# Reordering of the start-up loads, the first RMS statistic, the MLA head transposes and the expert-row gathers

A Trainium2 kernel in raw Bass, reviewed for correctness before it was run.

## The reference

~~~python
import math
import jax, jax.numpy as jnp
from jax import lax
import numpy as np
D_MODEL = 1024
BATCH = 1
SEQ = 512
DEPTH = 1
CHUNK = 64
EPS = 1e-6
NEG = -1e30
SWA_HEADS = 8
SWA_KV_HEADS = 2
SWA_HEAD_DIM = 64
SWA_WINDOW = 128
SWA_WINDOW_CHUNKS = SWA_WINDOW // CHUNK
MLA_HEADS = 8
MLA_Q_RANK = 256
MLA_KV_RANK = 128
MLA_NOPE_DIM = 64
MLA_ROPE_DIM = 32
MLA_V_DIM = 64
MLA_Q_BLOCK = 128
ROPE_THETA = 10000.0
SWA_Q_COLS = SWA_HEADS * SWA_HEAD_DIM
SWA_KV_COLS = SWA_KV_HEADS * SWA_HEAD_DIM
IN_COLS = SWA_Q_COLS + 2 * SWA_KV_COLS + MLA_Q_RANK + MLA_KV_RANK + MLA_ROPE_DIM
D_MIX = SWA_HEADS * SWA_HEAD_DIM + MLA_HEADS * MLA_V_DIM
PEER_HEADS = 8
PEER_N_KEYS = 128
PEER_N_EXPERTS = PEER_N_KEYS * PEER_N_KEYS
PEER_KEY_DIM = 128
PEER_TOPK = 16
PEER_TOKEN_BLOCK = 128
kernel_name = "hybrid_swa_mla_peer_adaln_block"
def rms_norm(x, g):
    xf = x.astype(jnp.float32)
    y = xf * lax.rsqrt(jnp.mean(xf * xf, axis=-1, keepdims=True) + EPS)
    return (y * g.astype(jnp.float32)).astype(x.dtype)
def rope(x, positions):
    d = x.shape[-1]
    freqs = ROPE_THETA ** (-jnp.arange(0, d, 2, dtype=jnp.float32) / d)
    ang = positions.astype(jnp.float32)[..., None] * freqs
    cos = jnp.cos(ang)[:, :, None, :]
    sin = jnp.sin(ang)[:, :, None, :]
    xf = x.astype(jnp.float32)
    x1, x2 = xf[..., : d // 2], xf[..., d // 2:]
    return jnp.concatenate([x1 * cos - x2 * sin, x1 * sin + x2 * cos], axis=-1).astype(x.dtype)
def alibi_slopes(n_heads):
    return jnp.exp2(-8.0 * jnp.arange(1, n_heads + 1, dtype=jnp.float32) / n_heads)
def swa_mixer(q, k, v, positions, q_norm, k_norm, sinks):
    B, S = q.shape[0], q.shape[1]
    NC = S // CHUNK
    G = SWA_HEADS // SWA_KV_HEADS
    W = SWA_WINDOW_CHUNKS
    q = rms_norm(q, q_norm).astype(jnp.float32) * (SWA_HEAD_DIM ** -0.5)
    k = rms_norm(k, k_norm).astype(jnp.float32)
    qc = q.reshape(B, NC, CHUNK, SWA_KV_HEADS, G, SWA_HEAD_DIM)
    def band(t):
        tc = t.reshape((B, NC, CHUNK) + t.shape[2:])
        pad = [(0, 0), (W - 1, 0)] + [(0, 0)] * (tc.ndim - 2)
        tp = jnp.pad(tc, pad)
        return jnp.concatenate([tp[:, j:j + NC] for j in range(W)], axis=2)
    kb = band(k)
    vb = band(v.astype(jnp.float32))
    pb = band(positions)
    scores = jnp.einsum('bcqkgd,bcskd->bckgqs', qc, kb)
    pq = positions.reshape(B, NC, CHUNK)
    dist = jnp.abs(pq[..., :, None] - pb[..., None, :]).astype(jnp.float32)
    slopes = alibi_slopes(SWA_HEADS).reshape(SWA_KV_HEADS, G)
    scores = scores - slopes[None, None, :, :, None, None] * dist[:, :, None, None]
    key_chunk = jnp.arange(NC)[:, None] - (W - 1) + jnp.arange(W * CHUNK)[None, :] // CHUNK
    valid = key_chunk >= 0
    scores = jnp.where(valid[None, :, None, None, None, :], scores, NEG)
    sink = sinks.astype(jnp.float32).reshape(SWA_KV_HEADS, G)[None, None, :, :, None, None]
    m = jnp.maximum(jnp.max(scores, axis=-1, keepdims=True), sink)
    p = jnp.exp(scores - m)
    denom = jnp.sum(p, axis=-1, keepdims=True) + jnp.exp(sink - m)
    o = jnp.einsum('bckgqs,bcskd->bcqkgd', p / denom, vb)
    return o.reshape(B, S, SWA_HEADS * SWA_HEAD_DIM)
def mla_mixer(c_q, c_kv, k_rope, positions, q_a_norm, kv_a_norm, w_uq, w_ukv, q_norm, k_norm):
    B, S = c_q.shape[0], c_q.shape[1]
    H = MLA_HEADS
    q = (rms_norm(c_q, q_a_norm) @ w_uq).reshape(B, S, H, MLA_NOPE_DIM + MLA_ROPE_DIM)
    q = jnp.concatenate([q[..., :MLA_NOPE_DIM], rope(q[..., MLA_NOPE_DIM:], positions)], axis=-1)
    kv = (rms_norm(c_kv, kv_a_norm) @ w_ukv).reshape(B, S, H, MLA_NOPE_DIM + MLA_V_DIM)
    k_nope, v = kv[..., :MLA_NOPE_DIM], kv[..., MLA_NOPE_DIM:]
    kr = rope(k_rope[:, :, None, :], positions)
    k = jnp.concatenate([k_nope, jnp.broadcast_to(kr, (B, S, H, MLA_ROPE_DIM))], axis=-1)
    q = rms_norm(q, q_norm).astype(jnp.float32) * ((MLA_NOPE_DIM + MLA_ROPE_DIM) ** -0.5)
    k = rms_norm(k, k_norm).astype(jnp.float32)
    v = v.astype(jnp.float32)
    outs = []
    for i in range(S // MLA_Q_BLOCK):
        start, end = i * MLA_Q_BLOCK, (i + 1) * MLA_Q_BLOCK
        s = jnp.einsum('bqhd,bkhd->bhqk', q[:, start:end], k[:, :end])
        q_chunk = (start + jnp.arange(MLA_Q_BLOCK)) // CHUNK
        k_chunk = jnp.arange(end) // CHUNK
        s = jnp.where(k_chunk[None, :] <= q_chunk[:, None], s, NEG)
        p = jax.nn.softmax(s, axis=-1)
        outs.append(jnp.einsum('bhqk,bkhd->bqhd', p, v[:, :end]))
    return jnp.concatenate(outs, axis=1).reshape(B, S, H * MLA_V_DIM)
def peer_ffn(h, w_query, sub_keys, u_table, v_table):
    B, S, D = h.shape
    T = B * S
    K = PEER_TOPK
    xt = h.reshape(T, D)
    q = (xt @ w_query).reshape(T, PEER_HEADS, 2, PEER_KEY_DIM // 2).astype(jnp.float32)
    s = jnp.einsum('thpd,hpnd->thpn', q, sub_keys.astype(jnp.float32))
    s_top, i_top = lax.top_k(s, K)
    cand = (s_top[:, :, 0, :, None] + s_top[:, :, 1, None, :]).reshape(T, PEER_HEADS, K * K)
    best, bi = lax.top_k(cand, K)
    ia, ib = bi // K, bi % K
    e = (jnp.take_along_axis(i_top[:, :, 0], ia, axis=-1) * PEER_N_KEYS
         + jnp.take_along_axis(i_top[:, :, 1], ib, axis=-1))
    g = jax.nn.softmax(best, axis=-1).astype(h.dtype)
    def block_fn(args):
        xb, eb, gb = args
        a = jax.nn.gelu(jnp.einsum('tkd,td->tk', u_table[eb], xb), approximate=False)
        return jnp.einsum('tk,tkd->td', gb * a, v_table[eb])
    nb = T // PEER_TOKEN_BLOCK
    y = lax.map(block_fn, (xt.reshape(nb, PEER_TOKEN_BLOCK, D),
                           e.reshape(nb, PEER_TOKEN_BLOCK, PEER_HEADS * K),
                           g.reshape(nb, PEER_TOKEN_BLOCK, PEER_HEADS * K)))
    return y.reshape(B, S, D)
def hybrid_layer(x, c, positions, w_ada, b_ada, norm1_g, norm2_g, w_in,
                 swa_q_norm, swa_k_norm, swa_sinks, mla_q_a_norm, mla_kv_a_norm,
                 mla_w_uq, mla_w_ukv, mla_q_norm, mla_k_norm, w_out,
                 peer_w_query, peer_sub_keys, peer_u, peer_v):
    B, S, D = x.shape
    ada = c @ w_ada + b_ada
    shift1, scale1, gate1, shift2, scale2, gate2 = [t[:, None, :] for t in jnp.split(ada, 6, axis=-1)]
    h = rms_norm(x, norm1_g) * (1.0 + scale1) + shift1
    z = h @ w_in
    o0 = SWA_Q_COLS
    o1 = o0 + SWA_KV_COLS
    o2 = o1 + SWA_KV_COLS
    o3 = o2 + MLA_Q_RANK
    o4 = o3 + MLA_KV_RANK
    q_a = z[..., :o0].reshape(B, S, SWA_HEADS, SWA_HEAD_DIM)
    k_a = z[..., o0:o1].reshape(B, S, SWA_KV_HEADS, SWA_HEAD_DIM)
    v_a = z[..., o1:o2].reshape(B, S, SWA_KV_HEADS, SWA_HEAD_DIM)
    out_a = swa_mixer(q_a, k_a, v_a, positions, swa_q_norm, swa_k_norm, swa_sinks)
    out_b = mla_mixer(z[..., o2:o3], z[..., o3:o4], z[..., o4:], positions,
                      mla_q_a_norm, mla_kv_a_norm, mla_w_uq, mla_w_ukv, mla_q_norm, mla_k_norm)
    mix = jnp.concatenate([out_a, out_b], axis=-1).astype(x.dtype) @ w_out
    x = x + gate1 * mix
    h2 = rms_norm(x, norm2_g) * (1.0 + scale2) + shift2
    x = x + gate2 * peer_ffn(h2, peer_w_query, peer_sub_keys, peer_u, peer_v)
    return x
def setup_inputs(seed: int = 0) -> dict:
    key = jax.random.key(seed)
    ks = jax.random.split(key, 24)
    f32 = jnp.float32
    L = DEPTH
    def nrm(k, shape, scale):
        return jax.random.normal(k, shape, f32) * scale
    def gain(k, shape):
        return 1.0 + 0.05 * jax.random.normal(k, shape, f32)
    x = jax.random.normal(ks[0], (BATCH, SEQ, D_MODEL), f32)
    c = jax.random.normal(ks[1], (BATCH, D_MODEL), f32)
    positions = (jnp.arange(SEQ, dtype=jnp.int32)[None, :]
                 + jax.random.randint(ks[2], (BATCH, 1), 0, 1024, dtype=jnp.int32))
    return {
        'x': x,
        'c': c,
        'positions': positions,
        'w_ada': nrm(ks[3], (L, D_MODEL, 6 * D_MODEL), 0.5 * D_MODEL ** -0.5),
        'b_ada': nrm(ks[4], (L, 6 * D_MODEL), 0.02),
        'norm1_g': gain(ks[5], (L, D_MODEL)),
        'norm2_g': gain(ks[6], (L, D_MODEL)),
        'w_in': nrm(ks[7], (L, D_MODEL, IN_COLS), D_MODEL ** -0.5),
        'swa_q_norm': gain(ks[8], (L, SWA_HEAD_DIM)),
        'swa_k_norm': gain(ks[9], (L, SWA_HEAD_DIM)),
        'swa_sinks': nrm(ks[10], (L, SWA_HEADS), 1.0),
        'mla_q_a_norm': gain(ks[11], (L, MLA_Q_RANK)),
        'mla_kv_a_norm': gain(ks[12], (L, MLA_KV_RANK)),
        'mla_w_uq': nrm(ks[13], (L, MLA_Q_RANK, MLA_HEADS * (MLA_NOPE_DIM + MLA_ROPE_DIM)), MLA_Q_RANK ** -0.5),
        'mla_w_ukv': nrm(ks[14], (L, MLA_KV_RANK, MLA_HEADS * (MLA_NOPE_DIM + MLA_V_DIM)), MLA_KV_RANK ** -0.5),
        'mla_q_norm': gain(ks[15], (L, MLA_NOPE_DIM + MLA_ROPE_DIM)),
        'mla_k_norm': gain(ks[16], (L, MLA_NOPE_DIM + MLA_ROPE_DIM)),
        'w_out': nrm(ks[17], (L, D_MIX, D_MODEL), D_MIX ** -0.5),
        'peer_w_query': nrm(ks[18], (L, D_MODEL, PEER_HEADS * PEER_KEY_DIM), D_MODEL ** -0.5),
        'peer_sub_keys': nrm(ks[19], (L, PEER_HEADS, 2, PEER_N_KEYS, PEER_KEY_DIM // 2), (PEER_KEY_DIM // 2) ** -0.5),
        'peer_u': nrm(ks[20], (L, PEER_N_EXPERTS, D_MODEL), D_MODEL ** -0.5),
        'peer_v': nrm(ks[21], (L, PEER_N_EXPERTS, D_MODEL), PEER_HEADS ** -0.5),
    }
def reference(x, c, positions, w_ada, b_ada, norm1_g, norm2_g, w_in,
              swa_q_norm, swa_k_norm, swa_sinks, mla_q_a_norm, mla_kv_a_norm,
              mla_w_uq, mla_w_ukv, mla_q_norm, mla_k_norm, w_out,
              peer_w_query, peer_sub_keys, peer_u, peer_v):
    for l in range(DEPTH):
        x = hybrid_layer(x, c, positions, w_ada[l], b_ada[l], norm1_g[l], norm2_g[l], w_in[l],
                         swa_q_norm[l], swa_k_norm[l], swa_sinks[l], mla_q_a_norm[l], mla_kv_a_norm[l],
                         mla_w_uq[l], mla_w_ukv[l], mla_q_norm[l], mla_k_norm[l], w_out[l],
                         peer_w_query[l], peer_sub_keys[l], peer_u[l], peer_v[l])
    return x
_drawn_inputs = setup_inputs
def setup_inputs(seed=0):
    import zlib
    import numpy as np
    out = dict(_drawn_inputs(seed))
    spreads = {}
    factors = {'norm1_g': 4.591,
     'swa_q_norm': 6.842,
     'swa_k_norm': 7.026,
     'mla_q_a_norm': 8.0,
     'mla_kv_a_norm': 4.289,
     'mla_q_norm': 8.0,
     'mla_k_norm': 8.0,
     'norm2_g': 5.47}
    for name, (base, spread) in spreads.items():
        noise = np.random.default_rng([zlib.crc32(name.encode()), seed]).standard_normal(out[name].shape)
        drawn = base * np.exp(spread * noise) if base else spread * noise
        out[name] = __import__('jax').numpy.asarray(drawn.astype(out[name].dtype))
    for name, factor in factors.items():
        out[name] = (out[name] * factor).astype(out[name].dtype)
    return out
~~~

## The kernel before

This version passed the check below.

Parts that the change does not touch are left out, as marked.

~~~python
import concourse.bass as bass
from concourse import mybir
from concourse.alu_op_type import AluOpType as ALU
from contextlib import ExitStack
F32 = mybir.dt.float32
F32R = mybir.dt.float32r
I32 = mybir.dt.int32
U32 = mybir.dt.uint32
ACT = mybir.ActivationFunctionType
X = mybir.AxisListType.X
P = 128
D = 1024
T = 512
KD = D // P
TT = T // P
EPS = 1e-6
NEG = -1e30
SH, SKV, SD = 8, 2, 64
SG = SH // SKV
MH, NOPE, ROPE, VD = 8, 64, 32, 64
QK = NOPE + ROPE
QRANK, KVRANK = 256, 128
IN_COLS = SH * SD + 2 * SKV * SD + QRANK + KVRANK + ROPE
Z_K = SH * SD
Z_V = Z_K + SKV * SD
Z_CQ = Z_V + SKV * SD
Z_CKV = Z_CQ + QRANK
Z_KR = Z_CKV + KVRANK
ROPE_THETA = 10000.0
PH, NK, KTOP, PD = 8, 128, 16, 64
NT = NK
HB = 4
CH = 512
DOT_BANKS = (7, 0)
TORD = (3, 0, 1, 2)
ND = TT - 1
XT = 32
XR = P // XT
TD = ND * P - XT
SLOTS = PH * KTOP
SU = SLOTS + SLOTS // XR
S0, SEARCH, BUILD, GP, GB = 11, 17, P // (2 * HB), 16, 4
NROWS = 7
NC = KTOP // 2 * (KTOP + 1)
MASKED = 1e33
PW = 260
PI2_A, PI2_B, PI2_C = 6.28125, 0.0019350051879882812, 3.019916050e-07
ROUND = 12582912.0
def slope(h):
    return 2.0 ** (-8.0 * (h + 1) / SH)
def build(nc, xT, c, positions, position_cols, w_ada, b_ada, norm1_g, norm2_g, w_in, swa_q_norm, swa_k_norm,
# ... lines 52 to 54 left out
    with ctx:
        def sem(name):
            return ctx.enter_context(nc.semaphore(name))
        BASE = 16512
        END = 229344
# ... lines 60 to 135 left out
        (wS, E, Ef, E2, wg, aa, cc, spread), at_t = region(at_t, [
            ("wS", [P, P], F32), ("E", [P, SLOTS], U32), ("Ef", [P, SLOTS], F32), ("E2", [P, SU - SLOTS], U32),
            ("wg", [P, SU], F32), ("aa", [P, SU], F32), ("cc", [P, SU], F32), ("spread", [P, XT], F32)])
        at_c = max(at_t, at_a)
        at4 = at_c
# ... lines 141 to 155 left out
        (y_tok,), at5 = region(at5, [("y_tok", [P, D], F32)])
        assert at5 <= at_t - 2 * SLOTS * 4 - 4 * (3 * SU + 2 * XT)
        ps = ctx.enter_context(nc.psum_tensor("ps", [P, 8, 512], F32))
        ada_ps = ps[:, 7, 0:6 * KD]
        abf = ps[:, 1, 0:2 * SLOTS].rearrange("p (a h k) -> p a h k", a=2, h=PH)
        gates = nc.dram_tensor("gates", (ND - 1, P, NT, P), F32).ap()
        gelus = nc.dram_tensor("gelus", (NT, P, TD), F32).ap()
        x1 = nc.dram_tensor("x1", (P, KD, T), F32).ap()
        more = nc.dram_tensor("more", (2, XT, SLOTS), F32).ap()
        keys = nc.dram_tensor("keys", (TT, P, 2 * PH * NK), F32).ap()
        x_in = sem("x_in")
        c_in = sem("c_in")
        small_in = sem("small_in")
        up_in = sem("up_in")
        chunk_in = [sem(f"chunk_in{i}") for i in range(6)]
        chunk_used = [sem(f"chunk_used{i}") for i in range(6)]
        acc_done = sem("acc_done")
        const = sem("const")
        sq1 = sem("sq1")
        sq1_sum = sem("sq1_sum")
        ms1 = sem("ms1")
        eps_ready = sem("eps_ready")
        sd1 = sem("sd1")
        ada_done = sem("ada_done")
        ada_read = sem("ada_read")
        ada_row = sem("ada_row")
        ada_row_sb = sem("ada_row_sb")
        shift_ready = sem("shift_ready")
        half_done = sem("half_done")
# ... lines 185 to 205 left out
        m_sd = sem("m_sd")
        m_ready = sem("m_ready")
        mt_ps = sem("mt_ps")
        mt_sb = sem("mt_sb")
        ang_ready = sem("ang_ready")
        trig_ready = sem("trig_ready")
# ... lines 212 to 287 left out
        for kind, j, at in (("ada", 2, 0), ("ada", 3, 1), ("ada", 0, 3), ("ada", 1, 4), ("in", 1, 2), ("in", 2, 0), ("in", 0, 1),
                            ("ada", 4, 3), ("ada", 5, 4), ("ada", 8, 3), ("ada", 9, 4), ("out", 0, 2), ("out", 1, 0),
                            ("ada", 6, 5), ("ada", 7, 5), ("query", 0, 2), ("query", 1, 0), ("ada", 10, 5), ("ada", 11, 5)):
            place[kind, j] = len(chunks)
            chunks.append((kind, weights_of[kind], j, min(CH, weights_of[kind].shape[1] - j * CH)))
            slot.append((at, uses[at]))
            uses[at] += 1
        ada_order = [j for kind, _, j, _ in chunks if kind == "ada"]
        direct = [ada_order[1], ada_order[3]]
        prepared = [j for j in ada_order if j not in direct]
        def acc(j):
            return (accs_late if j in (6, 7, 10, 11) else accs)[:, prepared.index(j) % 2, :]
        def ada_at(col):
            return ps[:, 3, col:col + 1] if col < KD else ada_ps[:, col:col + 1]
        def row_ps(j):
            return ps[0:1, 4 + direct.index(j), :]
        def row_cols(j):
            return CH if j == direct[0] else CH // 2
        def ada_rows(j):
            at = T * (1 + direct.index(j))
            return pb[:].rearrange("p a j k -> p (a j k)")[0:1, at:at + CH]
        def chunk(n):
            at = slot[n][0]
            return ring[at][:] if at < 3 else spare[at - 3]
        NSMALL = 11
        units = [("s", b, None, g) for b in range(TT) for g in range(SG)] + \
                [("m", b, h, 0) for b in range(TT) for h in range(MH)]
        NU = len(units)
        NSU = TT * SG
        LATE = 5
        def score_bank(u, half):
            return (0, 1, 2, 7)[2 * (u % 2) + half]
        def heads_of(kind):
            return 2 if kind == "s" else 1
# ... lines 322 to 335 left out
        def z_bank(q):
            return q % 6 if q < 2 * TT else 6
        build_at = {p: S0 + (p - 1) * (SEARCH + BUILD) + SEARCH for p in range(1, TT)}
        search_at = {p: build_at[p] - SEARCH for p in range(1, TT)}
        search_at[0] = 0
# ... lines 341 to 343 left out
        FILL, PAUSES, LAST = {1: 9, 2: 10, 3: 10}, 15, NT - 4
        def products(i):
            return 3 if i % 4 == 3 else 2
        row_step = []
        for p in range(1, TT):
            row_step += [search_at[p] + 2 + j * PAUSES // FILL[p] for j in range(FILL[p])]
            row_step += [build_at[p] + i for i in range(steps_of[p]) for _ in range(products(i))]
        assert len(row_step) >= SLOTS
        sums_at = [j * LAST // SU for j in range(SU)]
        more_at = tail_at + 2 + (SU - SLOTS) // 2
        row_step = row_step[:SLOTS] + [tail_at + 2 + j // 2 for j in range(SU - SLOTS)] + \
            [NT + n for n in sums_at]
        assert len(row_step) == 2 * SU
        own_low = [tail_at + 4 + 3 * j for j in range(5)]
        def low_done(m):
            mine = sum(o <= m for o in own_low)
            return (own_lo, mine) if m in own_low else (u_lo, m + 1 - mine)
        D_LAST = tuple(range(KD // 2, KD)) + tuple(range(KD // 2))
# ... lines 362 to 366 left out
        NGROUPS = 2 * sum(steps_of.values())
# ... lines 368 to 375 left out
        def _(sp):
# ... lines 377 to 425 left out
            for m in range(3, NT + 2):
# ... lines 427 to 439 left out
                if m == build_at[TT - 1] + 8:
                    sp.wait_ge(more_out, 32)
                    sp.dma_start(E2[:].bitcast(F32), more[0].rearrange("t (r k) -> (t r) k", r=XR)).then_inc(more_in, 16)
                    sp.dma_start(wg[:, SLOTS:SU], more[1].rearrange("t (r k) -> (t r) k", r=XR)).then_inc(more_in, 16)
                if m == tail_at + 4:
                    sp.wait_ge(oh_used, NGROUPS + 2)
# ... lines 446 to 453 left out
            sp.wait_ge(x1_out, 16)
            sp.wait_ge(row_used, 2 * SU - 5)
            sp.dma_start(res[:, KD // 2:KD, :], x1[:, KD // 2:KD, :]).then_inc(x1_in[0], 16)
            sp.wait_ge(row_used, 2 * SU)
            sp.dma_start(res[:, 0:KD // 2, :], x1[:, 0:KD // 2, :]).then_inc(x1_in[1], 16)
            for i, d in enumerate(D_LAST):
# ... lines 460 to 463 left out
        def _(pool):
            nc.gpsimd.memset(eps[:], EPS).then_inc(eps_ready, 1)
            nc.gpsimd.memset(ones[:], 1.0).then_inc(const, 1)
            nc.gpsimd.iota(iota[:], pattern=[[1, P]], base=0, channel_multiplier=0,
                           allow_small_or_imprecise_dtypes=True).then_inc(const, 1)
            nc.gpsimd.memset(ident[:], 0.0).then_inc(pool_step, 1)
            pool.wait_ge(pool_step, 1)
            nc.gpsimd.affine_select(out=ident[:], in_=ident[:], compare_op=ALU.not_equal, fill=1.0, base=0,
                                    pattern=[[-1, P]], channel_multiplier=1).then_inc(const, 1)
            def sum_squares(out, squares, ready, done, count):
                for k in range(1, count):
                    pool.wait_ge(ready, k + 1)
                    if k > 1:
                        pool.wait_ge(done, k - 1)
                    nc.gpsimd.tensor_tensor(out, squares[:, 0, :] if k == 1 else out, squares[:, k, :], ALU.add).then_inc(done, 1)
            sum_squares(rstd1, hT, sq1, sq1_sum, KD)
            for tt in range(TT):
                mk = heads(tt)[:, MH:2 * MH, :]
                if tt < TT - 1:
                    pool.wait_ge(up_sb, 2 * tt + 2)
                nc.gpsimd.tensor_copy(mk[:, :, NOPE:QK],
                                      z[:, tt, Z_KR:Z_KR + ROPE].unsqueeze(1).to_broadcast([P, MH, ROPE]))
                pool.wait_ge(up_sb, 2 * tt + 2)
                nc.gpsimd.tensor_copy(mk[:, :, 0:NOPE],
                                      kvm[:, tt, :].rearrange("p (h c) -> p h c", h=MH)[:, :, 0:NOPE]).then_inc(m_built, 1)
            sum_squares(rstd2[:], h2T, sq2, sq2_sum, KD - 1)
            def low_u(m):
                pool.wait_ge(t_hi, m + 1)
                nc.gpsimd.tensor_tensor(lo[m % 3][:], raw[m % 3][:], hi[m % 3][:].bitcast(F32), ALU.subtract).then_inc(u_lo, 1)
            def gather(g):
                if g == 0:
                    pool.wait_ge(e_ready, 1)
                    pool.wait_ge(x_tok_ready, 1)
                    pool.wait_ge(x1_out, 16)
                if g >= NROWS:
                    pool.wait_ge(row_used, g - NROWS + 1)
                if g == SLOTS:
                    pool.wait_ge(more_in, 32)
                table, slot_ = (u_rows, g) if g < SU else (v_rows, g - SU)
                at = E[:, slot_:slot_ + 1] if slot_ < SLOTS else E2[:, slot_ - SLOTS:slot_ - SLOTS + 1]
                nc.gpsimd.indirect_dma_start(rows[g % NROWS], None, table,
                                             bass.IndirectOffsetOnAxis(ap=at, axis=0)).then_inc(row_in[g % NROWS], 16)
            g = 0
            for m in range(NT):
                if m not in own_low:
                    low_u(m)
                most = g + (1 if m < build_at[1] else 3)
                while g < min(2 * SU, most) and (row_step[g - NROWS] <= m - 2 if g >= NROWS else m >= S0 + 3 + g):
                    gather(g)
                    g += 1
            while g < 2 * SU:
                gather(g)
                g += 1
        @block.scalar
        def _(act):
            steps = [0]
            def settled(ins):
                steps[0] += 1
                ins.then_inc(act_step, 1)
                act.wait_ge(act_step, steps[0])
            act.sem_inc(gelu_done, 1)
            act.sem_inc(g_sb, 2)
            for b in range(2):
                act.sem_inc(a_out[b], 16)
            act.dma_start(b_cols[:], b_ada).then_inc(small_in, 16)
            act.dma_start(g1[:], norm1_g).then_inc(small_in, 16)
            act.dma_start(g2[:], norm2_g).then_inc(small_in, 16)
            act.dma_start(posq[:], position_cols).then_inc(small_in, 16)
            act.dma_start(g_swa[:, 0, :], swa_q_norm.partition_broadcast(P)).then_inc(small_in, 16)
            act.dma_start(g_swa[:, SH, :], swa_k_norm.partition_broadcast(P)).then_inc(small_in, 16)
            act.dma_start(g_cq[:], mla_q_a_norm.partition_broadcast(P)).then_inc(small_in, 16)
            act.dma_start(g_ckv[:], mla_kv_a_norm.partition_broadcast(P)).then_inc(small_in, 16)
            act.dma_start(g_mla[0:QK, :], mla_norms).then_inc(small_in, 16)
            act.dma_start(sinks[:], swa_sinks.partition_broadcast(P)).then_inc(small_in, 16)
            act.dma_start(posk_i, positions.partition_broadcast(P)).then_inc(small_in, 16)
            act.wait_ge(eps_ready, 1)
            nc.scalar.activation(spent[:, 0:1], eps[:], ACT.Sqrt)
            act.wait_ge(x_in, 16)
            for k in range(KD):
                nc.scalar.activation(hT[:, k, :], res[:, k, :], ACT.Square).then_inc(sq1, 1)
            act.wait_ge(const, 1)
            act.wait_ge(ms1, 1)
            nc.scalar.activation(rstd1, ps[:, 6, :], ACT.Sqrt, bias=eps[:], scale=1.0 / D).then_inc(sd1, 1)
            for j in direct:
                act.wait_ge(ada_row, direct.index(j) + 1)
                nc.scalar.activation(ada_rows(j)[:, 0:row_cols(j)], row_ps(j)[:, 0:row_cols(j)], ACT.Copy).then_inc(ada_row_sb, 1)
            act.wait_ge(shift_ready, 1)
            for k in range(KD):
                act.wait_ge(h_scaled, k + 1)
                nc.scalar.activation(hT[:, k, :], hT[:, k, :], ACT.Identity, bias=ada[:, k:k + 1]).then_inc(h_ready, 1)
            act.dma_start(wuq[:], mla_w_uq.rearrange("(k p) n -> p k n", p=P)).then_inc(up_in, 16)
            act.dma_start(wukv[:], mla_w_ukv).then_inc(up_in, 16)
            def copy_z(n, tt):
                q = z_order.index(n) * TT + tt
                cols = chunks[place["in", n]][3]
                act.wait_ge(z_ps, q + 1)
# ... lines 560 to 581 left out
            act.wait_ge(z_var, 1)
            nc.scalar.activation(rz[:, :, SH:12], rz[:, :, SH:12], ACT.Sqrt).then_inc(z_sd, 1)
            copy_z(0, 0)
            square_queries(0)
# ... lines 586 to 589 left out
            def copy_projections(tt):
# ... lines 591 to 597 left out
                nc.scalar.activation(kvm[:, tt, :], ps[:, 2:4, :].rearrange("p a b -> p (a b)"), ACT.Copy).then_inc(up_sb, 1)
            def square_heads(tt):
                act.wait_ge(m_roped, tt + 1)
                nc.scalar.activation(msq_at(tt), heads(tt), ACT.Square).then_inc(m_sq, 1)
            def root_heads(tt):
                act.wait_ge(m_var, tt + 1)
                nc.scalar.activation(mrz[:, tt % 2, :], mrz[:, tt % 2, :], ACT.Sqrt).then_inc(m_sd, 1)
            def copy_four(tt, f, bank):
                act.wait_ge(mt_ps, 4 * tt + f + 1)
                nc.scalar.activation(qkT[0:QK, 4 * f:4 * f + 4, tt * P:(tt + 1) * P],
                                     ps[0:QK, bank, :].rearrange("p (h t) -> p h t", h=4), ACT.Copy,
                                     scale=g_mla[0:QK, 0:1] if f < 2 else 1.0).then_inc(mt_sb, 1)
            def copy_heads(tt):
                for f in range(4):
                    copy_four(tt, f, 4 + f % 2)
            def copy_queries(tt):
                act.wait_ge(zq_ps, tt + 1)
                nc.scalar.activation(qTs[:, :, tt * P:(tt + 1) * P], ps[:, tt, :].rearrange("p (g t) -> p g t", g=SG),
                                     ACT.Copy).then_inc(zq_sb, 1)
            def root_queries(tt):
                act.wait_ge(z_var, 2 + tt)
                nc.scalar.activation(rz[:, tt, 0:SH], rz[:, tt, 0:SH], ACT.Sqrt).then_inc(z_sd, 1)
            copy_projections(0)
            root_queries(0)
            copy_z(0, 1)
            square_heads(0)
            square_queries(1)
            root_heads(0)
            copy_projections(1)
            root_queries(1)
            copy_z(0, 2)
            square_heads(1)
            square_queries(2)
            root_heads(1)
            act.wait_ge(chunk_used[0], 2)
            copy_projections(2)
            root_queries(2)
            copy_z(0, 3)
            square_queries(3)
            copy_heads(0)
            root_queries(3)
            square_heads(2)
            copy_projections(3)
            for tt in range(TT):
                copy_queries(tt)
            copy_heads(1)
            square_heads(3)
            copy_heads(2)
            root_heads(3)
            def exponentials(u):
                kind, b, _, _ = units[u]
                act.wait_ge(biased, u + 1)
                nk = len(key_tiles(kind, b)) * P
                for j in range(heads_of(kind)):
                    if kind == "s":
                        src = pb[:, u % 4, j, 257 - nk:258]
                        dst = pb[:, u % 4, j, 256 - nk:257]
# ... lines 655 to 660 left out
            def copy_pt(u):
                kind, b, _, _ = units[u]
                act.wait_ge(pt_ps, u + 1)
                if u >= 2:
                    act.wait_ge(o_ps, u - 1)
                slots_ = slice(0, 4) if kind == "s" and b > 0 else slice(1, 4, 2) if kind == "s" else slice(0, b + 1)
                nc.scalar.activation(pt[:, u % 2, slots_, :], ps[:, 4 + u % 2, :].rearrange("p (s q) -> p s q", q=P)[:, slots_, :],
                                     ACT.Copy).then_inc(pt_sb, 1)
            exponentials(0)
            whi, n = parts["out", 0][0], place["out", 0]
            for u in range(NU):
                if u + 1 < NU:
                    exponentials(u + 1)
                copy_pt(u)
                if LATE <= u < LATE + 4:
                    copy_four(TT - 1, u - LATE, 4 + (u + 1) % 2)
                if u == 16:
                    act.wait_ge(chunk_in[slot[n][0]], 16 * (slot[n][1] + 1))
                    act.wait_ge(chunk_used[1], uses[1])
                if 16 <= u < 16 + KD:
                    last = nc.scalar.activation(whi[:, u - 16, :], chunk(n)[:, u - 16, :], ACT.Copy)
                    if u == 15 + KD:
                        last.then_inc(w_hi, 1)
                if u == 24:
                    act.wait_ge(o_sb, 16)
# ... lines 686 to 764 left out
            for n in range(NT):
# ... lines 766 to 779 left out
                if n == more_at:
                    act.wait_ge(row_used, SU)
                    nc.scalar.activation(ps[:, 1, 0:SU], aa[:], ACT.Gelu).then_inc(aa_gelu, 1)
                gelu(n)
                if n >= NT - 2:
# ... lines 785 to 795 left out
        def _(pe):
# ... lines 797 to 799 left out
            def modulation(j):
                order = prepared.index(j)
                pe.wait_ge(acc_done, order + 1)
                for q in range(CH // P):
                    col = j * (CH // P) + q
                    last = nc.tensor.matmul(ada_at(col), acc(j)[:, q * P:(q + 1) * P],
                                            ones[:, 0:1], start=True, stop=True)
                last.then_inc(ada_done, 1)
            def modulation_row(j):
# ... lines 809 to 814 left out
            def modulation_turned(j):
                if row_cols(j) < CH:
                    pe.wait_ge(half_done, 1)
                for q in range(row_cols(j) // P, CH // P):
                    nc.tensor.matmul(ada_at(j * (CH // P) + q), accs[:, 0, q * P:(q + 1) * P], ones[:, 0:1], start=True, stop=True)
                pe.wait_ge(ada_row_sb, direct.index(j) + 1)
                for q in range(row_cols(j) // P):
                    last = nc.tensor.matmul(ada_at(j * (CH // P) + q), ada_rows(j)[:, q * P:(q + 1) * P], ones[0:1, 0:1],
                                            start=True, stop=True)
                last.then_inc(ada_done, 1)
                pe.sem_inc(chunk_used[slot[place["ada", j]][0]], 1)
            pe.sem_inc(oh_used, 2)
            pe.wait_ge(const, 3)
            pe.wait_ge(c_in, 16)
            pe.wait_ge(sq1_sum, KD - 1)
            nc.tensor.matmul(ps[:, 6, :], ones[:], rstd1, start=True, stop=True).then_inc(ms1, 1)
            modulation_row(ada_order[1])
            modulation(ada_order[0])
            modulation_turned(ada_order[1])
            modulation_row(ada_order[3])
            modulation(ada_order[2])
            modulation_turned(ada_order[3])
            def z_tile(n, tt):
                at = place["in", n]
                q = z_order.index(n) * TT + tt
# ... lines 840 to 846 left out
                for k in range(KD):
                    if q == 0:
                        pe.wait_ge(h_ready, k + 1)
                    last = nc.tensor.matmul(ps[:, z_bank(q), 0:cols], hT[:, k, tt * P:(tt + 1) * P],
                                            chunk(at)[:, k, 0:cols], start=(k == 0), stop=(k == KD - 1))
                last.then_inc(z_ps, 1)
# ... lines 853 to 876 left out
            def project(tt):
# ... lines 878 to 887 left out
                for bank, c0 in ((2, 0), (3, 512)):
                    last = nc.tensor.matmul(ps[:, bank, :], kcT[:, 3, cols], wukv[:, c0:c0 + 512], start=True, stop=True)
                last.then_inc(up_ps, 1)
            def turn_four(tt, f, bank):
                for h in range(4):
                    last = nc.tensor.transpose(ps[0:QK, bank, h * P:(h + 1) * P], heads(tt)[:, 4 * f + h, :], ident[:])
                last.then_inc(mt_ps, 1)
            def turn_heads(tt):
                pe.wait_ge(m_ready, tt + 1)
                for f in range(4):
                    if 4 * tt + f >= 2:
                        pe.wait_ge(mt_sb, 4 * tt + f - 1)
                    turn_four(tt, f, 4 + f % 2)
            def turn_late(u):
                pe.wait_ge(m_ready, TT)
                pe.wait_ge(pt_sb, u)
                turn_four(TT - 1, u - LATE, 4 + (u + 1) % 2)
            project(0)
            z_tile(0, 1)
            project(1)
            z_tile(0, 2)
            project(2)
            z_tile(0, 3)
            turn_heads(0)
            project(3)
            def scores(u):
# ... lines 914 to 916 left out
                if 2 <= u < NSU + 3:
                    pe.wait_ge(biased, min(u - 1, NSU))
                if u >= NSU:
                    pe.wait_ge(exp_done, u - 2)
                if u == NSU:
                    pe.wait_ge(mt_sb, 4 * TT)
                q = slice(b * P, (b + 1) * P)
                tiles = key_tiles(kind, b)
                keys_ = slice(tiles[0] * P, (b + 1) * P)
                if kind == "s":
                    c0 = 512 - len(tiles) * P
                    for half in range(2):
                        rows = slice(half * SD, (half + 1) * SD)
                        last = nc.tensor.matmul(ps[:, score_bank(u, half), c0:512], qTs[rows, j0, q], kcT[rows, 0, keys_],
                                                start=True, stop=True)
                else:
                    last = nc.tensor.matmul(ps[:, u % 3, 0:len(tiles) * P], qkT[0:QK, sub, q], qkT[0:QK, MH + sub, keys_],
                                            start=True, stop=True)
                last.then_inc(s_done, 1)
            def transposes(u):
                kind, b, _, _ = units[u]
                pe.wait_ge(p_ready, u + 1)
                if u >= 2:
                    pe.wait_ge(pt_sb, u - 1)
                if LATE < u <= LATE + 4:
                    pe.wait_ge(mt_sb, 4 * (TT - 1) + u - LATE)
                for slot, j, c0, _ in pt_slots(kind, b):
                    last = nc.tensor.transpose(ps[:, 4 + u % 2, slot * P:(slot + 1) * P],
                                               p_view(u, kind)[:, j, c0:c0 + P], ident[:])
                last.then_inc(pt_ps, 1)
            def values(u):
                kind, b, sub, j0 = units[u]
                pe.wait_ge(pt_sb, u + 1)
                if u >= 2:
                    pe.wait_ge(o_sb, u - 1)
# ... lines 952 to 959 left out
                    last = nc.tensor.matmul(ps[64 * half:64 * half + 64, 3 * (u % 2) + 3, 0:P], v, pt[:, u % 2, slot, :],
                                            start=(kb == tiles[0]), stop=(kb == tiles[-1]))
                last.then_inc(o_ps, 1)
            for tt in range(3):
                turn_queries(tt)
            scores(0)
            scores(1)
            turn_queries(3)
            turn_heads(1)
            turn_heads(2)
            pe.wait_ge(mt_sb, 4 * (TT - 1))
            pe.wait_ge(zq_sb, TT)
            for u in range(NU):
                if u + 2 < NU:
                    scores(u + 2)
                transposes(u)
                if LATE <= u < LATE + 4:
                    turn_late(u)
                if u >= 1:
                    values(u - 1)
            values(NU - 1)
            pe.wait_ge(o_sb, NU)
            def product(out, key, at, hi_of, lo_of):
                whi, wlo = parts[key]
                for k in range(KD):
                    nc.tensor.matmul(out, whi[:, k, at:at + P], hi_of(k), start=(k == 0), stop=False)
# ... lines 986 to 1017 left out
            for tt in range(TT):
                cols = slice(tt * P, (tt + 1) * P)
                nc.tensor.matmul(ps[:, 5, tt:tt + 1], rstd2[:, cols], ones[:, 0:1], start=True, stop=False)
                last = nc.tensor.matmul(ps[:, 5, tt:tt + 1], h2T[:, KD - 1, cols], ones[:, 0:1], start=False, stop=True)
            last.then_inc(ms2, 1)
            for tt in range(TT):
# ... lines 1024 to 1106 left out
            def mix(n):
# ... lines 1108 to 1112 left out
                for d in (1, 2, 3, 6, 7, 4, 5, 0) if n == 0 else range(KD):
                    if n == 0 and d == 7:
                        pe.wait_ge(gelu_done, NT + 1)
                    if n == 0 and d == 4:
                        pe.wait_ge(row_used, SU)
                    if n == 0 and d == 0:
                        pe.wait_ge(gelu_done, NT + 2)
# ... lines 1120 to 1129 left out
            for d in D_LAST:
# ... lines 1131 to 1137 left out
                if d == D_LAST[0]:
                    pe.wait_ge(row_used, 2 * SU)
                    pe.wait_ge(spread_ready, 1)
                nc.tensor.transpose(ps[:, d, ND * P:T], y_tok[:, cols], ident[:])
                nc.tensor.matmul(ps[:, d, TD:ND * P], y_more[:, cols], spread[:], start=True, stop=True).then_inc(y_ps, 1)
        @block.vector
        def _(dve):
# ... lines 1145 to 1167 left out
            def modulation(piece, chunks_done):
                dve.wait_ge(ada_done, chunks_done)
                cols = slice(piece * KD, (piece + 1) * KD)
                settled(tt_(ada[:, cols], ps[:, 3, cols] if piece == 0 else ada_ps[:, cols], b_cols[:, cols], ALU.add))
            dve.wait_ge(c_in, 16)
            modulate(prepared[0])
            reverse(rstd1, sd1)
            modulate(prepared[1])
            def modulate_half(j):
# ... lines 1177 to 1179 left out
                dve.wait_ge(chunk_in[at], 16 * (before + 1))
                dve.wait_ge(ada_done, 1)
                sums = accs[:, 0, cols]
                settled(nc.vector.tensor_scalar(sums, chunk(n)[:, 0, cols], cT[:, 0:1], None, ALU.mult))
                for k in range(1, KD):
                    settled(nc.vector.scalar_tensor_tensor(out=sums, in0=chunk(n)[:, k, cols], scalar=cT[:, k:k + 1],
                                                           in1=sums, op0=ALU.mult, op1=ALU.add))
                dve.sem_inc(half_done, 1)
            modulate_half(direct[1])
            dve.wait_ge(small_in, 16 * NSMALL)
            modulation(1, 2)
            settled(nc.vector.scalar_tensor_tensor(out=gs[:], in0=ada[:, KD:2 * KD], scalar=1.0, in1=g1[:],
                                                   op0=ALU.add, op1=ALU.mult))
            for k in range(KD):
                nc.vector.scalar_tensor_tensor(out=hT[:, k, :], in0=res[:, k, :], scalar=gs[:, k:k + 1], in1=rstd1,
                                               op0=ALU.mult, op1=ALU.mult).then_inc(h_scaled, 1)
                if k == 1:
                    modulation(0, 4)
                    dve.sem_inc(shift_ready, 1)
            for f in range(ROPE // 2):
                last = nc.vector.memset(freq[:, f:f + 1], ROPE_THETA ** (-2.0 * f / ROPE))
            settled(last)
            tt_(g_mla[0:QK, 0:1], g_mla[0:QK, 0:1], g_mla[0:QK, 1:2], ALU.mult)
            settled(tt_(g_swa[:, 0, :], g_swa[:, 0, :], g_swa[:, SH, :], ALU.mult))
            settled(nc.vector.tensor_scalar(g_mla[0:QK, 0:1], g_mla[0:QK, 0:1], QK ** -0.5, None, ALU.mult))
            settled(nc.vector.tensor_scalar(g_swa[:, 0, :], g_swa[:, 0, :], SD ** -0.5, None, ALU.mult))
            nc.vector.tensor_copy(g_swa[:, 1:SKV, :], g_swa[:, 0, :].unsqueeze(1).to_broadcast([P, SKV - 1, SD]))
            nc.vector.tensor_copy(posk, posk_i)
            settled(nc.vector.tensor_copy(posqf[:], posq[:]))
            for sc in range(2):
                settled(tt_(ang[:, :, sc, :], posqf[:].unsqueeze(2).to_broadcast([P, TT, ROPE // 2]),
                            freq[:].unsqueeze(1).to_broadcast([P, TT, ROPE // 2]), ALU.mult))
# ... lines 1212 to 1220 left out
            settled(nc.vector.tensor_scalar(ang[:, :, 0, :], ang[:, :, 0, :], 1.5707963267948966, None, ALU.add))
            nc.vector.tensor_scalar(ang, ang, 3.1415925, -3.1415925, ALU.min, ALU.max).then_inc(ang_ready, 1)
            for b in range(TT):
                k0 = 0 if b else P
# ... lines 1225 to 1234 left out
            for tt in range(TT):
                dve.wait_ge(z_stat, tt + 1)
                nc.vector.tensor_reduce(ss[:, tt, SH:10], zsq_k[:, tt, :].rearrange("p (h d) -> p h d", d=SD), X, ALU.add)
            dve.wait_ge(z_stat, 2 * TT)
            nc.vector.tensor_scalar(rz[:, :, 10:11], ss[:, :, 10:11], 1.0 / QRANK, EPS, ALU.mult, ALU.add)
            settled(nc.vector.tensor_scalar(rz[:, :, 11:12], ss[:, :, 11:12], 1.0 / KVRANK, EPS, ALU.mult, ALU.add))
            nc.vector.tensor_scalar(rz[:, :, SH:10], ss[:, :, SH:10], 1.0 / SD, EPS, ALU.mult, ALU.add).then_inc(z_var, 1)
            dve.wait_ge(z_sd, 1)
            settled(nc.vector.reciprocal(rz[:, :, SH:12], rz[:, :, SH:12]))
            for tt in range(TT):
                zh = z[:, tt, Z_K:Z_V].rearrange("p (h d) -> p h d", d=SD)
                zc, zk = z[:, tt, Z_CQ:Z_CKV], z[:, tt, Z_CKV:Z_KR]
                settled(tt_(zh, zh, rz[:, tt, SH:10].unsqueeze(2).to_broadcast([P, SKV, SD]), ALU.mult))
                tt_(zh, zh, g_swa[:, 0:SKV, :], ALU.mult)
                nc.vector.scalar_tensor_tensor(out=zc, in0=zc, scalar=rz[:, tt, 10:11], in1=g_cq[:],
# ... lines 1250 to 1252 left out
            def sum_queries(tt):
                dve.wait_ge(zq_stat, tt + 1)
                nc.vector.tensor_reduce(ss[:, tt, 0:SH], zsq_q.rearrange("p (h d) -> p h d", d=SD), X, ALU.add).then_inc(zq_summed, 1)
                dve.wait_ge(zq_summed, tt + 1)
                nc.vector.tensor_scalar(rz[:, tt, 0:SH], ss[:, tt, 0:SH], 1.0 / SD, EPS, ALU.mult, ALU.add).then_inc(z_var, 1)
            dve.wait_ge(trig_ready, 1)
            def rope(tt):
# ... lines 1260 to 1273 left out
            def sum_heads(tt):
                dve.wait_ge(m_sq, tt + 1)
                settled(nc.vector.tensor_reduce(mss[:], msq_at(tt), X, ALU.add))
                nc.vector.tensor_scalar(mrz[:, tt % 2, :], mss[:], 1.0 / QK, EPS, ALU.mult, ALU.add).then_inc(m_var, 1)
            def norm_heads(tt):
                dve.wait_ge(m_sd, tt + 1)
                m = heads(tt)
                settled(nc.vector.reciprocal(mrz[:, tt % 2, :], mrz[:, tt % 2, :]))
                tt_(m, m, mrz[:, tt % 2, :].unsqueeze(2).to_broadcast([P, 2 * MH, QK]), ALU.mult).then_inc(m_ready, 1)
            def norm_queries(tt):
                dve.wait_ge(z_sd, 2 + tt)
                settled(nc.vector.reciprocal(rz[:, tt, 0:SH], rz[:, tt, 0:SH]))
                zh = z[:, tt, 0:Z_K].rearrange("p (h d) -> p h d", d=SD)
                tt_(zh, zh, rz[:, tt, 0:SH].unsqueeze(2).to_broadcast([P, SH, SD]), ALU.mult).then_inc(zqn_ready, 1)
            sum_queries(0)
            norm_queries(0)
# ... lines 1290 to 1305 left out
            def bias_and_max(u):
# ... lines 1307 to 1311 left out
                if kind == "s":
# ... lines 1313 to 1317 left out
                    settled(last)
                    nc.vector.tensor_reduce(nm[:, u % 4, :], pb[:, u % 4, :, 1 + k0:258], X, ALU.max, negate=True).then_inc(biased, 1)
                else:
                    settled(nc.vector.memset(ps[0:64, u % 3, b * P + 64:(b + 1) * P], NEG))
                    nc.vector.tensor_reduce(nm[:, u % 4, 0:1], ps[:, u % 3, 0:nk], X, ALU.max, negate=True).then_inc(biased, 1)
            def scale_probs(u):
                kind, b, _, _ = units[u]
# ... lines 1325 to 1420 left out
            def row_dot(g):
                if g == SLOTS:
                    dve.wait_ge(x_tok_ready, 2)
                dve.wait_ge(row_in[g % NROWS], 16 * (g // NROWS + 1))
                row = rows[g % NROWS]
                nc.vector.scalar_tensor_tensor(out=row, in0=row, scalar=1.0, in1=x_tok, op0=ALU.mult, op1=ALU.mult,
# ... lines 1427 to 1535 left out
            def row_sum(n):
                g = SU + n
                dve.wait_ge(row_in[g % NROWS], 16 * (g // NROWS + 1))
                dve.wait_ge(cc_ready, 1)
                if n == SLOTS:
# ... lines 1541 to 1558 left out
            dve.wait_ge(more_in, 32)
            tt_(cc[:], ps[:, 1, 0:SU], wg[:], ALU.mult).then_inc(cc_ready, 1)
            weigh(0)
            weigh(1)
# ... lines 1563 to 1584 left out
def kernel(**inputs):
# ... lines 1586 to 1612 left out
    args = {n: nc.dram_tensor(f"in_{n}", v.shape, mybir.dt.from_np(v.dtype), kind="ExternalInput").ap()
            for n, v in sent.items()}
    args["outT"] = nc.dram_tensor("out_T", (KD, P, T), F32, kind="ExternalOutput").ap()
# ... lines 1616 to 1619 left out
~~~

## The change

The change shortens the critical path of the block. The squares for the first norm are summed by accumulating fp32 matmuls against `ones` instead of by a chain of Pool adds, and only the three small tensors the modulation needs are loaded at the start, on their own semaphore. The transposes of MLA token tile 2 join those of tile 3 in the gaps of attention units 5 to 12, so the sliding-window units can start earlier. The V-row gathers no longer sit between Pool's low-part subtractions.

~~~diff
--- before.py
+++ after.py
@@ -165,15 +165,15 @@
         keys = nc.dram_tensor("keys", (TT, P, 2 * PH * NK), F32).ap()
         x_in = sem("x_in")
         c_in = sem("c_in")
         small_in = sem("small_in")
+        cols_in = sem("cols_in")
         up_in = sem("up_in")
         chunk_in = [sem(f"chunk_in{i}") for i in range(6)]
         chunk_used = [sem(f"chunk_used{i}") for i in range(6)]
         acc_done = sem("acc_done")
         const = sem("const")
         sq1 = sem("sq1")
-        sq1_sum = sem("sq1_sum")
         ms1 = sem("ms1")
         eps_ready = sem("eps_ready")
         sd1 = sem("sd1")
         ada_done = sem("ada_done")
@@ -308,9 +308,9 @@
             return pb[:].rearrange("p a j k -> p (a j k)")[0:1, at:at + CH]
         def chunk(n):
             at = slot[n][0]
             return ring[at][:] if at < 3 else spare[at - 3]
-        NSMALL = 11
+        NSMALL = 8
         units = [("s", b, None, g) for b in range(TT) for g in range(SG)] + \
                 [("m", b, h, 0) for b in range(TT) for h in range(MH)]
         NU = len(units)
         NSU = TT * SG
@@ -475,9 +475,8 @@
                     pool.wait_ge(ready, k + 1)
                     if k > 1:
                         pool.wait_ge(done, k - 1)
                     nc.gpsimd.tensor_tensor(out, squares[:, 0, :] if k == 1 else out, squares[:, k, :], ALU.add).then_inc(done, 1)
-            sum_squares(rstd1, hT, sq1, sq1_sum, KD)
             for tt in range(TT):
                 mk = heads(tt)[:, MH:2 * MH, :]
                 if tt < TT - 1:
                     pool.wait_ge(up_sb, 2 * tt + 2)
@@ -507,9 +506,9 @@
             for m in range(NT):
                 if m not in own_low:
                     low_u(m)
                 most = g + (1 if m < build_at[1] else 3)
-                while g < min(2 * SU, most) and (row_step[g - NROWS] <= m - 2 if g >= NROWS else m >= S0 + 3 + g):
+                while g < min(SU, most) and (row_step[g - NROWS] <= m - 2 if g >= NROWS else m >= S0 + 3 + g):
                     gather(g)
                     g += 1
             while g < 2 * SU:
                 gather(g)
@@ -524,19 +523,20 @@
             act.sem_inc(gelu_done, 1)
             act.sem_inc(g_sb, 2)
             for b in range(2):
                 act.sem_inc(a_out[b], 16)
-            act.dma_start(b_cols[:], b_ada).then_inc(small_in, 16)
-            act.dma_start(g1[:], norm1_g).then_inc(small_in, 16)
-            act.dma_start(g2[:], norm2_g).then_inc(small_in, 16)
-            act.dma_start(posq[:], position_cols).then_inc(small_in, 16)
-            act.dma_start(g_swa[:, 0, :], swa_q_norm.partition_broadcast(P)).then_inc(small_in, 16)
-            act.dma_start(g_swa[:, SH, :], swa_k_norm.partition_broadcast(P)).then_inc(small_in, 16)
-            act.dma_start(g_cq[:], mla_q_a_norm.partition_broadcast(P)).then_inc(small_in, 16)
-            act.dma_start(g_ckv[:], mla_kv_a_norm.partition_broadcast(P)).then_inc(small_in, 16)
-            act.dma_start(g_mla[0:QK, :], mla_norms).then_inc(small_in, 16)
-            act.dma_start(sinks[:], swa_sinks.partition_broadcast(P)).then_inc(small_in, 16)
-            act.dma_start(posk_i, positions.partition_broadcast(P)).then_inc(small_in, 16)
+            act.dma_start(b_cols[:], b_ada).then_inc(cols_in, 16)
+            act.dma_start(g1[:], norm1_g).then_inc(cols_in, 16)
+            act.dma_start(g2[:], norm2_g).then_inc(cols_in, 16)
+            def load_small():
+                act.dma_start(posq[:], position_cols).then_inc(small_in, 16)
+                act.dma_start(g_swa[:, 0, :], swa_q_norm.partition_broadcast(P)).then_inc(small_in, 16)
+                act.dma_start(g_swa[:, SH, :], swa_k_norm.partition_broadcast(P)).then_inc(small_in, 16)
+                act.dma_start(g_cq[:], mla_q_a_norm.partition_broadcast(P)).then_inc(small_in, 16)
+                act.dma_start(g_ckv[:], mla_kv_a_norm.partition_broadcast(P)).then_inc(small_in, 16)
+                act.dma_start(g_mla[0:QK, :], mla_norms).then_inc(small_in, 16)
+                act.dma_start(sinks[:], swa_sinks.partition_broadcast(P)).then_inc(small_in, 16)
+                act.dma_start(posk_i, positions.partition_broadcast(P)).then_inc(small_in, 16)
             act.wait_ge(eps_ready, 1)
             nc.scalar.activation(spent[:, 0:1], eps[:], ACT.Sqrt)
             act.wait_ge(x_in, 16)
             for k in range(KD):
@@ -546,8 +546,10 @@
             nc.scalar.activation(rstd1, ps[:, 6, :], ACT.Sqrt, bias=eps[:], scale=1.0 / D).then_inc(sd1, 1)
             for j in direct:
                 act.wait_ge(ada_row, direct.index(j) + 1)
                 nc.scalar.activation(ada_rows(j)[:, 0:row_cols(j)], row_ps(j)[:, 0:row_cols(j)], ACT.Copy).then_inc(ada_row_sb, 1)
+                if j == direct[0]:
+                    load_small()
             act.wait_ge(shift_ready, 1)
             for k in range(KD):
                 act.wait_ge(h_scaled, k + 1)
                 nc.scalar.activation(hT[:, k, :], hT[:, k, :], ACT.Identity, bias=ada[:, k:k + 1]).then_inc(h_ready, 1)
@@ -637,13 +639,13 @@
             copy_heads(0)
             root_queries(3)
             square_heads(2)
             copy_projections(3)
-            for tt in range(TT):
+            for tt in range(TT - 1):
                 copy_queries(tt)
+            square_heads(3)
+            copy_queries(TT - 1)
             copy_heads(1)
-            square_heads(3)
-            copy_heads(2)
             root_heads(3)
             def exponentials(u):
                 kind, b, _, _ = units[u]
                 act.wait_ge(biased, u + 1)
@@ -671,10 +673,10 @@
             for u in range(NU):
                 if u + 1 < NU:
                     exponentials(u + 1)
                 copy_pt(u)
-                if LATE <= u < LATE + 4:
-                    copy_four(TT - 1, u - LATE, 4 + (u + 1) % 2)
+                if LATE <= u < LATE + 8:
+                    copy_four(2 + (u - LATE) // 4, (u - LATE) % 4, 4 + (u + 1) % 2)
                 if u == 16:
                     act.wait_ge(chunk_in[slot[n][0]], 16 * (slot[n][1] + 1))
                     act.wait_ge(chunk_used[1], uses[1])
                 if 16 <= u < 16 + KD:
@@ -825,10 +827,12 @@
                 pe.sem_inc(chunk_used[slot[place["ada", j]][0]], 1)
             pe.sem_inc(oh_used, 2)
             pe.wait_ge(const, 3)
             pe.wait_ge(c_in, 16)
-            pe.wait_ge(sq1_sum, KD - 1)
-            nc.tensor.matmul(ps[:, 6, :], ones[:], rstd1, start=True, stop=True).then_inc(ms1, 1)
+            for k in range(KD):
+                pe.wait_ge(sq1, k + 1)
+                last = nc.tensor.matmul(ps[:, 6, :], ones[:], hT[:, k, :], start=(k == 0), stop=(k == KD - 1))
+            last.then_inc(ms1, 1)
             modulation_row(ada_order[1])
             modulation(ada_order[0])
             modulation_turned(ada_order[1])
             modulation_row(ada_order[3])
@@ -898,11 +902,12 @@
                     if 4 * tt + f >= 2:
                         pe.wait_ge(mt_sb, 4 * tt + f - 1)
                     turn_four(tt, f, 4 + f % 2)
             def turn_late(u):
-                pe.wait_ge(m_ready, TT)
+                tt, f = 2 + (u - LATE) // 4, (u - LATE) % 4
+                pe.wait_ge(m_ready, tt + 1)
                 pe.wait_ge(pt_sb, u)
-                turn_four(TT - 1, u - LATE, 4 + (u + 1) % 2)
+                turn_four(tt, f, 4 + (u + 1) % 2)
             project(0)
             z_tile(0, 1)
             project(1)
             z_tile(0, 2)
@@ -937,10 +942,10 @@
                 kind, b, _, _ = units[u]
                 pe.wait_ge(p_ready, u + 1)
                 if u >= 2:
                     pe.wait_ge(pt_sb, u - 1)
-                if LATE < u <= LATE + 4:
-                    pe.wait_ge(mt_sb, 4 * (TT - 1) + u - LATE)
+                if LATE < u <= LATE + 8:
+                    pe.wait_ge(mt_sb, 8 + u - LATE)
                 for slot, j, c0, _ in pt_slots(kind, b):
                     last = nc.tensor.transpose(ps[:, 4 + u % 2, slot * P:(slot + 1) * P],
                                                p_view(u, kind)[:, j, c0:c0 + P], ident[:])
                 last.then_inc(pt_ps, 1)
@@ -965,16 +970,15 @@
             scores(0)
             scores(1)
             turn_queries(3)
             turn_heads(1)
-            turn_heads(2)
-            pe.wait_ge(mt_sb, 4 * (TT - 1))
+            pe.wait_ge(mt_sb, 8)
             pe.wait_ge(zq_sb, TT)
             for u in range(NU):
                 if u + 2 < NU:
                     scores(u + 2)
                 transposes(u)
-                if LATE <= u < LATE + 4:
+                if LATE <= u < LATE + 8:
                     turn_late(u)
                 if u >= 1:
                     values(u - 1)
             values(NU - 1)
@@ -1185,9 +1189,9 @@
                     settled(nc.vector.scalar_tensor_tensor(out=sums, in0=chunk(n)[:, k, cols], scalar=cT[:, k:k + 1],
                                                            in1=sums, op0=ALU.mult, op1=ALU.add))
                 dve.sem_inc(half_done, 1)
             modulate_half(direct[1])
-            dve.wait_ge(small_in, 16 * NSMALL)
+            dve.wait_ge(cols_in, 48)
             modulation(1, 2)
             settled(nc.vector.scalar_tensor_tensor(out=gs[:], in0=ada[:, KD:2 * KD], scalar=1.0, in1=g1[:],
                                                    op0=ALU.add, op1=ALU.mult))
             for k in range(KD):
@@ -1198,8 +1202,9 @@
                     dve.sem_inc(shift_ready, 1)
             for f in range(ROPE // 2):
                 last = nc.vector.memset(freq[:, f:f + 1], ROPE_THETA ** (-2.0 * f / ROPE))
             settled(last)
+            dve.wait_ge(small_in, 16 * NSMALL)
             tt_(g_mla[0:QK, 0:1], g_mla[0:QK, 0:1], g_mla[0:QK, 1:2], ALU.mult)
             settled(tt_(g_swa[:, 0, :], g_swa[:, 0, :], g_swa[:, SH, :], ALU.mult))
             settled(nc.vector.tensor_scalar(g_mla[0:QK, 0:1], g_mla[0:QK, 0:1], QK ** -0.5, None, ALU.mult))
             settled(nc.vector.tensor_scalar(g_swa[:, 0, :], g_swa[:, 0, :], SD ** -0.5, None, ALU.mult))
~~~

## The check

The check is the build for the chip, then a run in the instruction-level simulator with its race detector on. The run must end, and the outputs must be finite and agree with the reference within bounds. The ways it can end:

A. it passes
B. a data race: two accesses to the same memory (SBUF, PSUM or DRAM) that nothing orders, a PSUM bank conflict among them
C. a semaphore race: a wait that different increments can meet, or an increment or clear that is not ordered with a wait and can change what the wait sees
D. deadlock or hang: instructions wait on each other for ever, whether the build finds the cycle, the simulator stops, or the run times out
E. NaN or inf turns up in an output or on the way
F. wrong values: finite, but they differ from the reference by more than the check allows
G. a read of memory that was never written or still holds another tile's data, or an access out of bounds
H. the build refuses the kernel: no space, an operand or instruction that the hardware rules do not allow, or a check of the builder such as low-precision accumulation
I. the chip stops the program with an error

## The review, before the run

**First norm on PE.** ACT writes `hT[:, k, :]` squares and increments `sq1` eight times. PE waits `sq1 >= k+1`, then accumulates into bank 6 with `start=(k == 0), stop=(k == KD - 1)`. No other matmul comes between, and nothing else uses bank 6 yet. The output is 512 fp32, exactly one bank.

`last.then_inc(ms1, 1)` follows all eight matmuls on one in-order engine. DVE overwrites `hT` only after `reverse(rstd1, sd1)`, and `sd1` follows ACT's wait on `ms1`, so that write-after-read is ordered. `ones` is covered by `pe.wait_ge(const, 3)`. `hT` went directly into the old Pool add and is already an operand of the z matmuls, so dtype trouble is unlikely. Both visible uses of `sq1_sum` are gone.

**Small loads.** `cols_in` gets 3 × 16 = 48, and DVE waits 48 before it reads `b_cols` and `g1`. `load_small` issues eight DMAs, giving 128 = 16 × `NSMALL`. DVE's wait now sits before the first visible use of `g_mla`, `g_swa`, `posq` and `posk_i`; the modulation, `gs`, `hT` scaling and `freq` memsets before it read none of them. ACT's use of `g_mla` as a scale comes through `m_ready` and `mt_ps`, after that wait. Any region a small load writes had to stay untouched from the start in the old version, so issuing the load later adds no overlap. `ada_rows` starts at column T of `pb`, leaving the first T columns clear if `posk_i` lives there.

**Late transposes.** Units 5 to 12 map to (tile 2, f 0–3), then (tile 3, f 0–3), identically on PE and ACT.
- At u=5 PE raises `mt_ps` to 9, and ACT's `copy_four(2, 0, 4)` waits for 9.
- After that copy `mt_sb` is 9, and `transposes(6)`, which reuses bank 4, waits 8+6−5 = 9.
- At u=12 the bank is 5, and `transposes(13)` waits 16.
- Before writing, `turn_late(u)` waits `pt_sb >= u`, so unit u−1's copy has left the bank.
- The pre-loop `pe.wait_ge(mt_sb, 8)` covers banks 4 and 5 after `turn_heads(1)`.
- `scores(16)` runs in iteration 14 and waits 16, which iteration 12 supplies.

**ACT order.** `square_heads(3)` now precedes `copy_queries(3)` and `copy_heads(1)`. PE's `scores(0)` and `scores(1)` use banks 0, 1, 2 and 7, so they need only query copies 0 to 2, which still come first. RoPE of tile 3 needs `up_sb` = 8 from `copy_projections(3)`, also earlier. No cycle appears in visible code.

**Least trusted place.** The storage behind `msq_at(3)`, `heads(2)` and `heads(3)` is not shown. If `msq_at(3)` overlaid `heads(1)`, the earlier square would race with `turn_heads(1)`. A double buffer is safe because `root_heads(1)` already waited for the earlier reduction; squares kept in unused `qkT` columns would be safe too.

The wait on `chunk_used[0]` suggests that later heads share ring slot 0, which "out" chunk 1 reuses. The load's gate must follow the transposes. A gate counting `mt_ps` or `mt_sb` keeps its meaning, because the transpose order is unchanged. A gate counting units could race, since `heads(3)` now lives to unit 12 rather than 8. A DVE step in units 9 to 12 that needs a load gated on `mt_sb` 16 would deadlock. Neither is visible.

**Gathers.** `min(SU, most)` stops the loop at U rows; the tail loop issues the V rows. `row_sum` is scheduled at steps NT+n, after every `low_u`, so no low-part step waits for a deferred gather. Row reuse still waits `row_used >= g - NROWS + 1`, and `E2` still waits `more_in`.

**Numerics.** The sum of squares stays fp32, with only its order changed. The V sums do not change.

A 70%, B 13%, C 2%, D 7%, E 1%, F 3%, G 2%, H 2%, I 0%.

Forecast: A

## The result

The version passed the check. It also gave the right result on a Trainium2 chip.

## Which parts matter

Each of these was run through the same check:

- the change without its part at lines 528 to 645 (from `act.dma_start(b_cols[:], b_ada).then_inc(small_in, 16)`) of the kernel before: deadlocked ("DeadlockException: Deadlock detected! / simulate(): machine quiescent with 49 timeline(s) still parked — deadlock: /   core 0 I-1259: parked on SemWait { wait: SyncWait { sync_type: semaphore, id: 145, ant_name: Some("up_sb"), wait_mode: sem_ge_imm, wait_value: Some(2), wait_reg: None }, receive_overhead_ns: 35 }")
- the change without its part at lines 902 to 970 (from `pe.wait_ge(m_ready, TT)`) of the kernel before: was refused by the build ("IndexError: index 16 for dimension 1 is out of range [0, 16) for [128, 16, 96]. Note bass does not support negative indexing. /   line 797, in build: @block.tensor /   line 981, in _: turn_late(u)")

## Why

**The coupled halves, which the two partial runs decide.** Leaving out the ACT part puts the `b_cols`, `g1` and `g2` loads back on `small_in`, so nothing raises `cols_in`.

In DVE's code `dve.wait_ge(cols_in, 48)` stands before `dve.sem_inc(shift_ready, 1)`. In ACT's code `act.wait_ge(shift_ready, 1)` stands before `copy_projections(0)`, which raises `up_sb`. DVE therefore never releases ACT, and a waiter on `up_sb` at 2 stays parked. That fits Pool's first wait (`2 * tt + 2` with tt = 0) and the printed message. The message does not show DVE's own wait.

That partial version also keeps ACT's `copy_heads(2)` before the unit loop, while PE now makes those transposes inside the loop. By the code this is a second cycle, which the run did not get far enough to show.

Leaving out the PE part at 902 to 970 keeps the loop's `LATE + 8` but restores `turn_four(TT - 1, u - LATE, ...)`. At u = 9, f is 4, and `heads(tt)[:, 4 * f + h, :]` asks for index 16 of 16. That is the IndexError the build gave.

**Banks 4 and 5.** `turn_late(u)` writes bank 4 + (u+1) % 2, which held unit u−1's probabilities.
- `pe.wait_ge(pt_sb, u)` puts that write after ACT's `copy_pt(u - 1)`.
- `transposes(u + 1)` reuses the bank, and `pe.wait_ge(mt_sb, 8 + u - LATE)` gives 9 for unit 6 and 16 for unit 13. The copies at units 5 to 12 raise `mt_sb` to exactly these counts.
- Before the loop, `pe.wait_ge(mt_sb, 8)` covers tile 1's copies.

Had the upper limit stayed at `LATE + 4`, units 10 to 13 would write over head transposes with no wait on their copies (not run).

**MLA readiness.** `scores(16)` is issued in iteration 14 and waits for `mt_sb` 16, after the last late transpose in iteration 12. The old `turn_late` needed `m_ready` at TT already at unit 5. The new one needs 3 there and 4 from unit 9, so this wait only got weaker.

**The first statistic.** PE waits for `sq1` at k + 1 before each of eight matmuls, and only k = 0 has `start`. No other group touches bank 6 in between. By the Trainium skill's "PSUM — Partial Sum Buffer", a second start in that bank would clear the bits and lose the partial sum. DVE overwrites `hT` only after `sd1`, which follows `ms1`, which sits on the last matmul. `rstd1` is now written by the square root before anyone reads it.

**Small loads.** `cols_in` reaches 3 × 16 = 48, and `small_in` 8 × 16 = 128 = 16 × `NSMALL`. The second wait precedes the printed DVE uses of `g_mla`, `g_swa`, `posk_i` and `posq`. Keeping `NSMALL` at 11 would ask for 176 and never be met (not run).

**Gathers.** SU is 160. In the old loop, gather 167 needed `row_step[160]`, which is NT + 0 = 128, while m − 2 is at most 125. At most seven V-row gathers (160 to 166) could have been issued early, and they move to the tail. Each keeps its `row_used` wait, and by `row_step` the sums that read them come from step NT on.

**Not settled.** The storage behind `msq_at` and `heads`, and the reuse of the ring slots, are in lines left out. That nothing there races rests on the race detector's pass. The gather change and the PE statistic were not run on their own, and no timing is shown.

## On a chip

A simulator pass is no proof for the chip. The Trainium skill's "PSUM — Partial Sum Buffer" says two engines on one bank and quadrant at once raise an error and can return wrong data. Here the version also gave the right result on a Trainium2 chip, which is a run, not a proof for every timing.

## The review in hindsight

The forecast was right. What decided it was counting the late transposes through: units 5 to 12 "identically on PE and ACT", `transposes(6)` waiting for 9 and `transposes(13)` for 16. The 48 and 128 counts for the split loads closed the other main risk. The left-out-part runs confirm that these places must change together.

The review left 7% on a deadlock and 13% on a race, mostly for storage and gates in lines left out, which is fair.

One small omission is that it never compared the `m_ready` waits. The old line `pe.wait_ge(m_ready, TT)` at unit 5 was stricter than the new `tt + 1`, which shows from the printed code alone that this wait asks for no more than before. On the gathers, it did not count that at most seven V rows were affected.

## What to carry to other kernels

When one load group is split over two semaphores, recount every increment against every wait on both. A wait whose increments never move can stall engines several steps downstream, and the message may name only one of those. When work moves from before a loop into its trips, change the producer's range, the consumer's range, the index mapping and the bank-reuse wait together, and count them at the first and last trip. Here the old index mapping with the new range gave an out-of-range index, and load increments left on the old semaphore explain the deadlock.
